# A change to a kernel

A Trainium2 kernel in raw Bass. Each change is traced through the code before it is run; then its result is given, and at the end why.

## The inputs

From the reference program:

~~~python
D_MODEL = 1024
BATCH = 1
SEQ = 512
DEPTH = 2
GRID_W = 64
CTX_LEN = 256
HEAD_DIM = 64
D_MIX = D_MODEL
A_HEADS = D_MIX // (2 * HEAD_DIM)
A_DIM = A_HEADS * HEAD_DIM
B_Q_HEADS = D_MIX // (2 * HEAD_DIM)
B_KV_HEADS = max(1, B_Q_HEADS // 4)
B_Q_DIM = B_Q_HEADS * HEAD_DIM
B_KV_DIM = B_KV_HEADS * HEAD_DIM
C_HEADS = D_MIX // HEAD_DIM
C_DIM = C_HEADS * HEAD_DIM
EVEN_SPLITS = (3 * A_DIM, A_DIM, A_HEADS, A_HEADS, A_HEADS, A_HEADS, B_Q_DIM, B_KV_DIM, B_KV_DIM)
IN_EVEN = sum(EVEN_SPLITS)
IN_ODD = 3 * C_DIM
SHORT_CONV = 3
DELTA_CHUNK = 64
Q_BLOCK = 128
NA_ROWS_MAX = 8
NA_COLS = 16
ROPE_THETA = 10000.0
N_EXPERTS = 16
EXPERT_FF = D_MODEL
EC_CAPACITY = 2
N_EVEN = (DEPTH + 1) // 2
N_ODD = DEPTH // 2
EPS = 1e-6
F32 = jnp.float32
kernel_name = 'hybrid_deltanet_gqa_natten_ecmoe_dit'
~~~

The reference program's inputs, by name, type and shape:

~~~text
x: float32 [1, 512, 1024]
c: float32 [1, 1024]
ctx: float32 [1, 256, 1024]
c_ctx: float32 [1024]
ada_w: float32 [2, 1024, 6144]
ada_b: float32 [2, 6144]
ln1_g: float32 [2, 1024]
ln2_g: float32 [2, 1024]
even_w_in: float32 [1, 1024, 2848]
even_conv_w: float32 [1, 3, 1536]
even_a_log: float32 [1, 2, 8]
even_dt_bias: float32 [1, 2, 8]
even_out_norm_g: float32 [1, 64]
even_q_norm_g: float32 [1, 64]
even_k_norm_g: float32 [1, 64]
even_w_out: float32 [1, 1024, 1024]
odd_w_in: float32 [1, 1024, 3072]
odd_rpb: float32 [1, 16, 15, 31]
odd_w_out: float32 [1, 1024, 1024]
router_w: float32 [2, 1024, 16]
expert_w_gate: float32 [2, 16, 1024, 1024]
expert_w_up: float32 [2, 16, 1024, 1024]
expert_w_down: float32 [2, 16, 1024, 1024]
final_norm_g: float32 [1024]
~~~

## The kernel

This version passes the check below. Parts that the changes do not touch are left out, as marked.

~~~python
from contextlib import ExitStack
import numpy as np
import concourse.bass as bass
from concourse import mybir
from concourse.alu_op_type import AluOpType as ALU
ACT = mybir.ActivationFunctionType
AX = mybir.AxisListType.X
F32 = mybir.dt.float32
P = 128
D = 1024
KT = D // P
CTX, LAT = 256, 512
TOK = CTX + LAT
# ... lines 14 to 16 left out
AH = 8
# ... lines 18 to 21 left out
RING = 8
# ... lines 23 to 30 left out
MODROWS = ((0, 1), (4, 3), (2, 5))
# ... lines 32 to 51 left out
def bias_windows(rpb):
    q, wi = np.meshgrid(np.arange(128), np.arange(256), indexing="ij")
    out = []
    for j in (0, 1, 3):
        qc, qr = 16 * j + q // 8, q % 8
        kc, kr = 16 * j - 8 + wi // 8, wi % 8
        first = np.clip(qc - 8, 0, 48)
        near = (kc >= first) & (kc < first + 16)
# ... lines 60 to 64 left out
def lay_out(a):
# ... lines 66 to 73 left out
    for l in range(2):
        for r in range(3):
            for q in range(4):
                first = MODROWS[r][q // 2] * 1024 + q % 2 * 512
                adab[l, 32 * q:32 * q + 2, r] = a["ada_b"][l, first:first + 512]
# ... lines 79 to 112 left out
def build(nc, t, out):
    ctx = ExitStack()
    with ctx:
# ... lines 116 to 142 left out
        def region(first, words, pattern=None, **kw):
            assert first + words <= WORK, (first, words, WORK)
            ap = work[:, first:first + words]
            return ap.rearrange(pattern, **kw) if pattern else ap
        gb_rows = nc.dram_tensor("gb_rows", [32, TOK], F32, kind="Internal").ap()
# ... lines 148 to 151 left out
        mask_rows = nc.dram_tensor("mask_rows", [2 * NT, P, AH * P], F32, kind="Internal").ap()
        beta_rows = nc.dram_tensor("beta_rows", [2 * NT, P, AH * P], F32, kind="Internal").ap()
# ... lines 154 to 156 left out
        def add(kind, *args):
            stream.append((kind, args))
# ... lines 159 to 209 left out
        def ada_gates_pe(pe, l):
# ... lines 211 to 215 left out
            for g, (w, v) in enumerate(gates_of(l)):
# ... lines 217 to 223 left out
        def ada_finish_act(act, l):
            for g, (w, v) in enumerate(gates_of(l)):
# ... lines 226 to 276 left out
        def norm_act(act, n, tiles, junk, ctx_too, w, A, ready, by_tile=False):
# ... lines 278 to 280 left out
            for i, tt in enumerate(tiles):
# ... lines 282 to 576 left out
        def gqa_pe(pe):
# ... lines 578 to 581 left out
            def scores(n):
# ... lines 583 to 591 left out
                for e, bank, first, width in parts:
# ... lines 593 to 595 left out
                    mm = pe.matmul(ps[:, bank, col:col + width], QT[half(e), c, tt * P:(tt + 1) * P],
                                   KTB[half(e), first:first + width], start=True, stop=True)
# ... lines 598 to 696 left out
                    ada_rows_dve(dve, l, r, 7)
                if n == 5:
                    ada_finish_dve(dve, 0, (1,))
                turned(n)
                if n % 4 == 0 and n >= 4:
                    heads_out(n // 4 - 1)
            ada_rows_dve(dve, 1, 2, 7)
            heads_out(NT - 1)
        def gqa_act(act):
            def exponentials(n):
                if n >= 2:
                    act.wait_ge(gq_tr, exps(n - 1))
                i, at = 2 * (n % 2), 2 * n
                if short(n):
                    for e in range(2):
                        act.wait_ge(gq_max, at + e + 1)
                        nc.scalar.activation(PB[:, n % 2, e, 0:CTX], ps[:, 2 * e, 0:CTX], ACT.Exp, bias=NEGM[:, i + e:i + e + 1],
                                             accum_out=RSUM[:, at + e:at + e + 1]).then_inc(gq_exp, 1)
                    return
                act.wait_ge(gq_max, at + 1)
                nc.scalar.activation(PB[:, n % 2, 0, 0:512], ps[:, 0, :], ACT.Exp, bias=NEGM[:, i:i + 1],
                                     accum_out=RSUM[:, at:at + 1]).then_inc(gq_exp, 1)
                act.wait_ge(gq_max, at + 2)
                nc.scalar.activation(PB[:, n % 2, 1, :], SCORES[:, TOK:2 * TOK], ACT.Exp, bias=NEGM[:, i + 1:i + 2],
                                     accum_out=RSUM[:, at + 1:at + 2]).then_inc(gq_exp, 1)
                nc.scalar.activation(PB[:, n % 2, 0, 512:TOK], ps[:, 1, 0:256], ACT.Exp, bias=NEGM[:, i:i + 1],
                                     accum_out=RINV[:, at:at + 1]).then_inc(gq_exp, 1)
            def turned(n):
                act.wait_ge(gq_tr, exps(n, 2))
                if n >= 2:
                    act.wait_ge(gq_pv, n - 1)
                width = CTX if short(n) else 512
                nc.scalar.copy(PT[:, n % 2, 1, 0:width], ps[:, 4, 0:width]).then_inc(gq_pta, 1)
            def inverses(tt):
                act.wait_ge(hd_r, tt + 1)
                if tt >= 2:
                    act.wait_ge(gq_o, tt - 1)
                nc.scalar.copy(RBG[:, tt % 2, :], ps[:, 5, :]).then_inc(hd_rb, 1)
            exponentials(0)
            for n in range(PAIRS):
                if n + 1 < PAIRS:
                    exponentials(n + 1)
                turned(n)
                if n % 4 == 3:
                    inverses(n // 4)
        XS = region(16200, 2 * XW, "p (b n) -> p b n", b=2)
        CV = region(16200 + 2 * XW, 2 * XW, "p (b n) -> p b n", b=2)
        CC = region(7168, 3 * TOK, "p (b n) -> p b n", b=3)
        QKVT = region(20900, NT * 3 * 512, "p (t n) -> p t n", t=NT)
        cv_zero, cv_x, cv_c, cv_s, cv_tr, cv_outd, cv_outa = (sem(n) for n in (
            "cv_zero", "cv_x", "cv_c", "cv_s", "cv_tr", "cv_outd", "cv_outa"))
# ... lines 748 to 762 stand in the diff
            return max(batch[-1] + 1 for batch in DECAYS if n in batch)
        def first_decay(n):
            return min(batch[0] for batch in DECAYS if n in batch)
        def conv_pe(pe):
            def back(c):
                pe.wait_ge(cv_s, c + 1)
                if c < 2:
                    pe.wait_ge(gate_ok, c + 3)
                if c >= 2:
                    pe.wait_ge(cv_outd, c - 1)
                    pe.wait_ge(cv_outa, c - 1)
                b = 4 + 2 * (c % 2)
                for tt in range(NT):
                    bank, col = (b, (tt - CT) * P) if tt >= CT else (b + 1, tt * P)
                    tr = pe.transpose(ps[:, bank, col:col + P], CC[:, c % 3, tt * P:(tt + 1) * P], IDENT)
                tr.then_inc(cv_tr, 1)
            for c in range(CONV_TILES):
                if c >= 2:
                    pe.wait_ge(cv_x, c - 1)
                w = landed(pe, U_CONV + c).rearrange("p (k n) -> p k n", k=KT)
                b = 2 * (c % 2)
                if c < 2:
                    pe.wait_ge(gate_ok, c + 1)
                for k in range(KT):
                    pe.matmul(ps[:, b + 1, 0:CTX], w[:, k, :], A[:, k, 0:CTX], start=(k == 0), stop=(k == KT - 1))
                    mm = pe.matmul(ps[:, b, :], w[:, k, :], A[:, k, LO:LO + LAT], start=(k == 0), stop=(k == KT - 1))
                mm.then_inc(w_free, 1)
                if c >= 2:
                    back(c - 2)
            back(CONV_TILES - 2)
            back(CONV_TILES - 1)
        def conv_act(act):
            act.wait_ge(gq_pv, PAIRS)
            act.wait_ge(gq_o, NT)
            act.wait_ge(g_rows, 16)
            act.wait_ge(cv_zero, 1)
            for c in range(CONV_TILES + 3):
                if c < CONV_TILES:
                    act.wait_ge(w_free, U_CONV + c + 1)
                    if c >= 2:
                        act.wait_ge(cv_c, c - 1)
                    nc.scalar.copy(XS[:, c % 2, 1:1 + CTX], ps[:, 2 * (c % 2) + 1, 0:CTX])
                    nc.scalar.copy(XS[:, c % 2, 2 + CTX:2 + TOK], ps[:, 2 * (c % 2), :]).then_inc(cv_x, 1)
                if 1 <= c <= CONV_TILES:
                    m = c - 1
                    act.wait_ge(cv_c, m + 1)
                    if m >= 3:
                        act.wait_ge(cv_tr, m - 2)
                    nc.scalar.activation(CC[:, m % 3, 0:CTX], CV[:, m % 2, 0:CTX], ACT.Silu)
                    nc.scalar.activation(CC[:, m % 3, CTX:TOK], CV[:, m % 2, CTX + 1:TOK + 1], ACT.Silu).then_inc(cv_s, 1)
                    if c == CONV_TILES - 1:
                        dnorm_roots_act(act)
                if c >= 3:
                    m = c - 3
# ... lines 817 to 828 stand in the diff
            dve.wait_ge(g_rows, 16)
            for g in (0, 1 + CTX, XW - 1):
                last = nc.vector.memset(XS[:, :, g:g + 1], 0.0)
            last.then_inc(cv_zero, 1)
            for c in range(CONV_TILES + 2):
                if c < CONV_TILES:
                    dve.wait_ge(cv_x, c + 1)
                    if c >= 2:
                        dve.wait_ge(cv_s, c - 1)
                    y, x, n = CV[:, c % 2, 0:XW - 2], XS[:, c % 2, :], XW - 2
                    step(nc.vector.tensor_scalar(y, x[:, 0:n], CW[:, c, 0:1], None, ALU.mult))
                    step(nc.vector.scalar_tensor_tensor(y, x[:, 1:n + 1], CW[:, c, 1:2], y, ALU.mult, ALU.add))
                    nc.vector.scalar_tensor_tensor(y, x[:, 2:n + 2], CW[:, c, 2:3], y, ALU.mult, ALU.add).then_inc(cv_c, 1)
                if c >= 2:
                    m = c - 2
                    dve.wait_ge(cv_tr, m + 1)
                    nc.vector.tensor_copy(QKVT[:, CT:NT, m * P:(m + 1) * P],
                                          ps[:, 4 + 2 * (m % 2), :].rearrange("p (t n) -> p t n", n=P)).then_inc(cv_outd, 1)
                if c == CONV_TILES - 2:
                    dnorm_sums_dve(dve)
                elif c == CONV_TILES - 1:
                    dnorm_roots_dve(dve, step)
                    dnorm_scale_dve(dve, 0)
                elif c >= CONV_TILES:
                    dnorm_scale_dve(dve, c - CONV_TILES + 1)
        ORDER = [(0, 0), (1, 1), (1, 0), (0, 1), (2, 0), (5, 1), (3, 0), (4, 1), (4, 0), (3, 1), (5, 0), (2, 1)]
        RUNS = [(0, 4), (4, 6), (6, 12)]
        FIRST = 4
        def heads(first, n=P):
            return region(first, 8 * n, "p (h n) -> p h n", h=8)
        WX = ring_t[:, :].rearrange("p (s h n) -> p s h n", s=8, h=8)
        RMS = [region(0, 4096, "p (s h n) -> p s h n", s=4, h=8), WX[:, 4:8]]
        GT = region(19288, 1024, "p (t n) -> p t n", t=2)
        EBS = [heads(4096), heads(5120), heads(6144), heads(19288)]
        VLO = region(7168, 1024, "p (m n) -> p m n", m=32)
        NB = region(8192, 1024, "p (c r) -> p c r", c=32)
        T64S = [H[:, 0:2, 0:512].rearrange("p t (h n) -> p t h n", h=8)] + [
            region(first, 1024, "p (t h n) -> p t h n", t=2, h=8) for first in (4096, 8192)]
        WB = region(9216, 1024, "p (i c) -> p i c", i=32)
        VUP = region(10240, 1024, "p (m n) -> p m n", m=32)
        OUTER = region(11264, 256)
        KTR = region(16200, NT * 512, "p (t q n) -> p t q n", t=NT, q=4)
        S = region(30504, 1024, "p (d q n) -> p d q n", d=2, q=4)
        DO = heads(31528, HD)
        ATB = region(5120, 2048, "p (b h n) -> p b h n", b=2, h=8)
        RR, VN = heads(7168, HD), heads(7680, HD)
        KTL = region(10240, 1024, "p (b h n) -> p b h n", b=2, h=8)
        DSS = region(20312, 96 * 3, "p (w n) -> p w n", w=3)
        DSILU = region(20600, 1)
        def DJ(tt):
            return H[:, 2 + 2 * (tt % 2):4 + 2 * (tt % 2), 0:512]
        def RM(g):
# ... lines 881 to 888 left out
        row_land, tile_out = ([sem(f"{n}{b}") for b in range(4)] for n in ("row_land", "tile_out"))
        tile_in = [sem(f"tile_in{b}") for b in range(2)]
        (dn_e, dn_rb, dn_t, dn_kt, dn_qt, dn_rm, dn_eye, dn_v, dn_wd, dn_lp, dn_la, dn_ld, dn_cp, dn_cd, dn_ktl, dn_ok, dn_ra) = (
# ... lines 892 to 905 left out
        def cp(what, i):
            first = 5 * i if first_of(i) else 5 * i - 2
            return {"ks": first + 1, "qs": first + 2, "x": 5 * i + 3, "sm": 5 * i + (4 if last_of(i) else 6),
# ... lines 909 to 964 left out
        def prep_pe(pe, g):
# ... lines 966 to 969 left out
            elif g == 2:
                pe.wait_ge(dn_ok, FIRST)
            for t_, tt in enumerate(GROUPS[g]):
# ... lines 973 to 978 left out
            for t_, tt in enumerate(GROUPS[g]):
# ... lines 980 to 1066 left out
                mm = pe.matmul(ps[:, 2 + i % 2, q * P:(q + 1) * P], qtr(tt)[:, q, :], S[:, d, q, :], start=True, stop=True)
            mm.then_inc(dn_cp, 1)
        def chunks_pe(pe, lo, hi):
            g = RUNS.index((lo, hi))
            pe.wait_ge(dn_la, lv(VAB_, g, 1))
            if g == 2:
                pe.wait_ge(dn_ld, lv2(VAB_, 1))
            if g < 2:
                pe.wait_ge(dn_rm, 8 * (g + 2))
            chunk_first_pe(pe, lo)
            for i in range(lo, hi):
                tt, d = ORDER[i]
                pe.wait_ge(dn_cd, cd("rr", i))
                if i >= 1:
                    pe.wait_ge(dn_cd, cd("vn", i - 1))
                for h in range(8):
                    mm = pe.matmul(ps[:, 4, h * HD:(h + 1) * HD], WX[:, w_slot(tt, d), h, :], RR[:, h, :],
                                   start=True, stop=True)
                mm.then_inc(dn_cp, 1)
                if i + 1 < hi:
                    chunk_first_pe(pe, i + 1)
                pe.wait_ge(dn_cd, cd("vn", i))
                pe.wait_ge(dn_ktl, i + 1)
                if i >= 1:
                    pe.wait_ge(dn_cd, cd("s", i - 1))
                for q in range(4):
                    mm = pe.matmul(ps[:, 5, q * P:(q + 1) * P],
                                   KTL[:, i % 2, 2 * q:2 * q + 2, :].rearrange("p h n -> p (h n)"),
                                   VN[:, 2 * q:2 * q + 2, :].rearrange("p h n -> p (h n)"), start=True, stop=True)
                mm.then_inc(dn_cp, 1)
                pe.wait_ge(tile_in[i % 2], 16 * (i // 2 + 1))
                for h in range(8):
                    mm = pe.matmul(ps[:, 6 + i % 2, h * HD:(h + 1) * HD], attn(i, h), VN[:, h, :],
                                   start=True, stop=True)
                mm.then_inc(dn_cp, 1)
        def dn_pe(pe):
            prep_pe(pe, 0)
            prep_pe(pe, 1)
            levels_pe(pe, 0)
            chunks_pe(pe, *RUNS[0])
            prep_pe(pe, 2)
            levels_pe(pe, 1)
            chunks_pe(pe, *RUNS[1])
            levels_pe(pe, 2, lambda: [yt_pe(pe, n) for n in range(2)])
            chunks_pe(pe, *RUNS[2])
        def pack_act(act, g):
            for s in range(4):
                act.wait_ge(dn_rm, muls(g, s) - 4)
                for b in range(4):
                    r = slice(32 * b, 32 * b + 32)
                    last = nc.scalar.copy(packed(s)[r], RM(g)[r, s, :, 32 * b:32 * b + 32])
# ... lines 1118 to 1125 stand in the diff
            last.then_inc(dn_e, 1)
        def decay_exp_act(act, n):
            act.wait_ge(dn_e, first_decay(n) + n + 1)
            nc.scalar.activation(DECAY(n), DECAY(n), ACT.Exp, scale=-1.0).then_inc(dn_e, 1)
        def turned_act(act, n):
            g, t_ = n // 2, n % 2
            tt = GROUPS[g][t_]
            act.wait_ge(dn_t, 4 * g + t_ + 1)
            nc.scalar.copy(KTR[:, tt].rearrange("p q n -> p (q n)"), ps[:, gram_bank(t_, 0), :]).then_inc(dn_kt, 1)
            nc.scalar.copy(QKVT[:, tt, 0:512], ps[:, gram_bank(t_, 0) + 1, :]).then_inc(dn_qt, 1)
        def pair_psum(rows, bank, d):
            return ps[rows, bank, d * 256:d * 256 + 256].rearrange("p (h n) -> p h n", h=8)
        def diag(v, s):
            return v.rearrange("p (t d h) n -> p d t h n", t=2, d=2)[:, s]
        def levels_act(act, g):
            t64 = T64S[g]
            act.wait_ge(dn_v, 3 * g + 2)
            if g == 1:
                act.wait_ge(tile_out[0], spilled(0, 3))
            w = WX[:, w_slots(g):w_slots(g) + 4].rearrange("p (t d) h n -> p d t h n", d=2)
            for b in range(2):
                r = slice(32 * b, 32 * b + 32)
                nc.scalar.copy(t64[r, :, :, 32 * b:32 * b + 32], diag(VLO, 0)[r])
                r = slice(64 + 32 * b, 96 + 32 * b)
                nc.scalar.copy(t64[r, :, :, 32 * b:32 * b + 32], diag(VUP, 1)[r])
            if g < 2:
                act.wait_ge(tile_out[3], spilled(3, g + 2))
            for t_ in range(2):
                act.wait_ge(dn_lp, lp(GT_, g, t_))
                if g < 2:
                    nc.scalar.activation(GT[96:128, t_, :], ps[96:128, LBANK[t_][1], :], ACT.Copy, scale=-1.0)
                nc.scalar.activation(GT[32:64, t_, :], ps[32:64, LBANK[t_][0], :], ACT.Copy, scale=-1.0).then_inc(dn_la, 1)
            act.wait_ge(dn_zero, g // 2 + 1)
            for t_ in range(2):
                act.wait_ge(dn_lp, lp(V32_, g, t_))
                if g < 2:
                    nc.scalar.copy(w[64:96, 0, t_, :, 96:128], pair_psum(slice(64, 96), LBANK[t_][1], 0))
                    nc.scalar.copy(t64[64:96, t_, :, 32:64], pair_psum(slice(64, 96), LBANK[t_][1], 1))
                    nc.scalar.copy(w[96:128, 1, t_, :, 64:96], pair_psum(slice(96, 128), LBANK[t_][1], 1))
                nc.scalar.copy(w[0:32, 0, t_, :, 32:64], pair_psum(slice(0, 32), LBANK[t_][0], 0))
                nc.scalar.copy(t64[32:64, t_, :, 0:32], pair_psum(slice(32, 64), LBANK[t_][0], 0))
                nc.scalar.copy(w[32:64, 1, t_, :, 0:32], pair_psum(slice(32, 64), LBANK[t_][0], 1)).then_inc(dn_la, 1)
            for t_ in range(2):
                for d in range(2 if g < 2 else 1):
                    act.wait_ge(dn_lp, lp(G64_, g, t_, d))
                    last = nc.scalar.activation(g64(g, 2 * t_ + d)[64:128].rearrange("p h n -> p (h n)"),
                                                ps[64:128, LBANK[t_][d], :], ACT.Copy, scale=-1.0)
                last.then_inc(dn_la, 1)
            for t_ in range(2):
                act.wait_ge(dn_lp, lp(VAB_, g, t_, 0))
                last = nc.scalar.copy(w[0:64, 0, t_, :, 64:128], ps[0:64, LBANK[t_][0], :].rearrange("p (h n) -> p h n", h=8))
                if g < 2:
                    act.wait_ge(dn_lp, lp(VAB_, g, t_, 1))
                    last = nc.scalar.copy(w[64:128, 1, t_, :, 0:64],
                                          ps[64:128, LBANK[t_][1], :].rearrange("p (h n) -> p h n", h=8))
                last.then_inc(dn_la, 1)
        def dn_act(act):
            turned_act(act, 0)
            turned_act(act, 1)
            pack_act(act, 0)
            turned_act(act, 2)
            turned_act(act, 3)
            pack_act(act, 1)
            levels_act(act, 0)
            turned_act(act, 4)
            turned_act(act, 5)
            pack_act(act, 2)
            levels_act(act, 1)
            act.wait_ge(dn_v, 8)
            for n in range(2):
                gated_square(act, n)
            gated_roots(act, 0, 2)
            levels_act(act, 2)
        def prep_dve(dve, g, step):
            for s in range(4):
                n = 4 * g + s
# ... lines 1202 to 1208 stand in the diff
                n = 4 * g + s
                dve.wait_ge(row_land[n % 4], 16 * (g + 1))
                e = EB(n).rearrange("p (b e) n -> p b e n", e=2)
                nc.vector.tensor_tensor(e, gram_view(s // 2, 1), e, ALU.mult).then_inc(dn_rm, 1)
        class Inverse:
            def __init__(self, dve, g, step):
                self.g, self.step, self.done = g, step, 0
                dve.wait_ge(dn_ra, g + 1)
                dve.wait_ge(dn_eye, 2 * (g + 1))
                blocks = H[:, 4:6, 0:512].rearrange("p t (m c) -> p c t m", c=32)
                step(nc.vector.transpose(NB.rearrange("p c (t m) -> p c t m", t=2), blocks))
            def steps(self, count):
                for j in range(self.done, min(self.done + count, 31)):
                    k = 31 - j
                    o = OUTER[:, 0:k * (j + 1)].rearrange("p (i c) -> p i c", i=k)
                    self.step(nc.vector.tensor_tensor(o, bc(NB[:, j + 1:32, j:j + 1], [P, k, j + 1]),
                                                      bc(WB[:, j:j + 1, 0:j + 1], [P, k, j + 1]), ALU.mult))
                    self.step(nc.vector.tensor_tensor(WB[:, j + 1:32, 0:j + 1], WB[:, j + 1:32, 0:j + 1], o, ALU.subtract))
                    self.done = j + 1
            def end(self):
                self.steps(31)
                nc.vector.transpose(VLO.rearrange("p m c -> p c m"), WB.rearrange("p i c -> p c i")).then_inc(dn_v, 1)
                nc.vector.transpose(VUP.rearrange("p m i -> p i m"), WB).then_inc(dn_v, 1)
        def levels_zero_dve(dve, g):
            if g == 1:
                dve.wait_ge(tile_out[0], spilled(0, 3))
            nc.vector.memset(T64S[g][0:32, :, :, 32:64], 0.0)
            nc.vector.memset(T64S[g][96:128, :, :, 0:32], 0.0).then_inc(dn_v, 1)
        def levels_dve(dve, stage):
            g, t64 = 2, T64S[2]
            w = WX[:, w_slots(g):w_slots(g) + 4].rearrange("p (t d) h n -> p d t h n", d=2)
            if stage == V32_:
                dve.wait_ge(dn_zero, g // 2 + 1)
            for t_ in range(2):
                dve.wait_ge(dn_lp, lp(stage, g, t_))
                if stage == GT_:
                    nc.vector.tensor_scalar(GT[96:128, t_, :], ps[96:128, LBANK[t_][1], :], -1.0, None, ALU.mult) \
                        .then_inc(dn_ld, 1)
                elif stage == V32_:
                    nc.vector.tensor_copy(w[64:96, 0, t_, :, 96:128], pair_psum(slice(64, 96), LBANK[t_][1], 0))
                    nc.vector.tensor_copy(t64[64:96, t_, :, 32:64], pair_psum(slice(64, 96), LBANK[t_][1], 1))
                    nc.vector.tensor_copy(w[96:128, 1, t_, :, 64:96], pair_psum(slice(96, 128), LBANK[t_][1], 1)) \
                        .then_inc(dn_ld, 1)
                elif stage == G64_:
                    nc.vector.tensor_scalar(g64(g, 2 * t_ + 1)[64:128].rearrange("p h n -> p (h n)"),
                                            ps[64:128, LBANK[t_][1], :], -1.0, None, ALU.mult).then_inc(dn_ld, 1)
                else:
                    nc.vector.tensor_copy(w[64:128, 1, t_, :, 0:64],
                                          ps[64:128, LBANK[t_][1], :].rearrange("p (h n) -> p h n", h=8)).then_inc(dn_ld, 1)
        def col(v):
            return bc(v.unsqueeze(2), [P, 8, HD])
# ... lines 1260 to 1312 left out
        def dn_dve(dve, step):
# ... lines 1314 to 1335 left out
            def beside(i):
                if i < 8:
                    gated_gain(dve, step, i - 2)
                elif i == 9:
                    gated_sums(dve, 2)
                elif i == 10:
# ... lines 1342 to 1352 left out
        def eye_pool(pool, g):
# ... lines 1354 to 1358 left out
            first = flat[:, 0:32]
            nc.gpsimd.memset(bass.AP(first.tensor, first.offset, [first.ap[0], [33, 32]]), 1.0).then_inc(dn_eye, 1)
        def decay_pool(pool, n):
            tt, d = PREP[n]
            pool.wait_ge(dn_e, decays_to(n) + n + 1)
            if n >= 1:
                pool.wait_ge(tile_out[0], 16 * n)
            beta = GB[:, tt, d, 1, :].rearrange("p (t h) -> p t h", t=2)
            nc.gpsimd.tensor_tensor(BETA, DECAY(n), bc(beta.unsqueeze(3), [P, 2, 4, P]), ALU.mult).then_inc(dn_rb, 1)
            mask = AMASK[:, d, :].unsqueeze(1).unsqueeze(1)
            nc.gpsimd.tensor_tensor(DECAY(n), DECAY(n), bc(mask, [P, 2, 4, P]), ALU.mult).then_inc(dn_rb, 1)
        def levels_pool(pool, g):
            pool.wait_ge(dn_v, 3 * g + 2)
            pool.wait_ge(dn_zero, g // 2 + 1)
            pool.wait_ge(dn_eye, 2 * min(g + 2, 3))
            w = WX[:, w_slots(g):w_slots(g) + 4].rearrange("p (t d) h n -> p d t h n", d=2)
            for b in range(4):
                r = slice(32 * b, 32 * b + 32)
                for d in range(2):
                    last = nc.gpsimd.tensor_copy(w[r, d, :, :, 32 * b:32 * b + 32], diag((VUP, VLO)[d], d)[r])
            last.then_inc(dn_wd, 1)
        def keys_pool(pool, i):
            tt, d = ORDER[i]
            if first_of(i):
                g = [lo for lo, _ in RUNS].index(i)
                pool.wait_ge(dn_la, lv(VAB_, g, 1))
                if g == 2:
                    pool.wait_ge(dn_ld, lv2(VAB_, 1))
            if i >= 2:
                pool.wait_ge(dn_cp, cp("sm", i - 2))
            k = QKVT[:, tt, 512:1024].rearrange("p (h n) -> p h n", h=8)
            nc.gpsimd.tensor_tensor(KTL[:, i % 2], k, col(v4(EK)[:, tt, d, :]), ALU.mult).then_inc(dn_ktl, 1)
        def zero_pool(first):
            nc.gpsimd.memset(ring_t[:, first * 1024:(first + 4) * 1024], 0.0).then_inc(dn_zero, 1)
        def dn_pool(pool):
            pool.wait_ge(masks_in, 32)
            for n in range(2 * NT):
                decay_pool(pool, n)
            pool.wait_ge(cv_c, CONV_TILES)
            nc.gpsimd.memset(S.rearrange("p d q n -> p (d q n)"), 0.0)
            pool.wait_ge(cv_tr, CONV_TILES)
            pool.wait_ge(tile_out[3], 16 * 2 * NT)
            eye_pool(pool, 0)
            zero_pool(0)
            eye_pool(pool, 1)
            levels_pool(pool, 0)
            for i in range(4):
                keys_pool(pool, i)
            eye_pool(pool, 2)
            levels_pool(pool, 1)
            keys_pool(pool, 4)
            keys_pool(pool, 5)
            pool.wait_ge(dn_lp, lp(G64_, 1, 1, 1))
            zero_pool(4)
            levels_pool(pool, 2)
            for i in range(6, 12):
                keys_pool(pool, i)
        yb_in = sem("yb_in")
        def grouped_turned(sp):
            sp.wait_ge(dn_lp, lp(VAB_, 2, 1, 1))
            sp.wait_ge(gq_o, NT)
            for tt in range(NT - 1):
                sp.dma_start(YT[:, tt, 0:4, :].rearrange("p k n -> p (k n)"), YC[:, tt, 512:1024]).then_inc(yb_in, 16)
# ... lines 1422 to 1449 stand in the diff
                    sp.wait_ge(dn_lp, lp(V32_, 0, 1))
                sp.dma_start(EB(n), mask_rows[n].rearrange("p (h n) -> p h n", h=8)).then_inc(row_land[n % 4], 16)
            def betas(g):
                for s in range(4):
                    sp.dma_start(RM(g)[:, s], beta_rows[4 * g + s].rearrange("p (h n) -> p h n", h=8)).then_inc(rm_in[g % 2], 16)
            def spill(n):
                sp.wait_ge(dn_rm, muls(n // 4, n % 4))
                sp.dma_start(attn_rows[n], EB(n).rearrange("p h n -> p (h n)")).then_inc(tile_out[n % 4], 16)
            def spill_group(g):
                for n in range(4 * g, 4 * g + 4):
                    spill(n)
                for n in range(4 * g, 4 * g + 4):
                    sp.wait_ge(tile_out[n % 4], spilled(n % 4, g + 1))
                    if g < 2:
                        decay(n + 4)
            def back(i):
                if i >= 2:
                    sp.wait_ge(dn_cp, cp("av", i - 2))
                to = ATB[:, i % 2].rearrange("p h n -> p (h n)").rearrange("p (t n) -> p t n", t=2)
                if i < FIRST:
                    to = H[:, 2 + 2 * (i % 2):4 + 2 * (i % 2), 0:512]
                sp.dma_start(to, attn_rows[PREP.index(ORDER[i])].rearrange("p (t n) -> p t n", t=2)) \
                    .then_inc(tile_in[i % 2], 16)
            sp.wait_ge(w_free, U_CONV + CONV_TILES)
            sp.wait_ge(tile_out[0], 16 * 2 * NT)
            sp.wait_ge(tile_out[3], 16 * 2 * NT)
            betas(0)
            for n in range(4):
                decay(n)
            betas(1)
            spill_group(0)
            spill_group(1)
            sp.wait_ge(dn_lp, lp(G64_, 0, 1, 1))
            betas(2)
            sp.wait_ge(dn_la, lv(VAB_, 0, 1))
            for i in range(FIRST):
                back(i)
            spill_group(2)
            for i in range(FIRST, 12):
                if i == 8:
                    grouped_turned(sp)
                back(i)
            sp.wait_ge(dn_cp, cp("x", 9))
            stream_units(sp, U_OUT0 + 4, U_OUT0 + 8)
            sp.wait_ge(dn_cp, cp("x", 10))
            stream_units(sp, U_OUT0 + 2, U_OUT0 + 3)
            sp.wait_ge(dn_cp, cp("av", 10))
            sp.dma_start(YT[:, NT - 1, 0:4, :].rearrange("p k n -> p (k n)"), YC[:, NT - 1, 512:1024]).then_inc(yb_in, 16)
            sp.wait_ge(dn_cp, cp("x", 11))
        og_ok, yt_tr, yt_ok, h_back, h_late, op_mm, op_ok, op_x = (sem(n) for n in (
            "og_ok", "yt_tr", "yt_ok", "h_back", "h_late", "op_mm", "op_ok", "op_x"))
# ... lines 1501 to 1503 left out
        def finished(n):
            return max(i for i, (tt, _) in enumerate(ORDER) if tt == YORDER[n]) + 1
# ... lines 1506 to 1553 left out
        def outproj0_pe(pe):
# ... lines 1555 to 1575 left out
            for j in range(2 * NT):
                if j < 4:
                    half_products(j, range(4, KT))
                elif j < 2 * NT - 1:
# ... lines 1580 to 1722 left out
        def route_act(act, l):
            root_table(act)
            for n, tt in enumerate(routed_tiles(l)):
# ... lines 1726 to 1793 left out
        LATE = [region(first, 2 * D, "p (j n) -> p j n", j=2) for first in (15360, 17408)] + [
# ... lines 1795 to 1823 left out
        NPAIR = NE // 2
# ... lines 1825 to 1933 left out
        def rows_sync(sp, l):
# ... lines 1935 to 1938 left out
            for n, i in enumerate(tiles):
# ... lines 1940 to 1967 left out
        def landings(l, p, i, u0):
            n = 24 * p + i
            s = n % SLOTS[l]
            first = u0 // RING + 3 * NPAIR * l if s < 8 else 3 if s < 12 else 6
            return first + n // SLOTS[l] + 1
# ... lines 1973 to 2117 left out
        def moe_dve(dve, l, u0, step):
# ... lines 2119 to 2151 left out
            for p in range(NPAIR):
# ... lines 2153 to 2180 left out
                elif l == 0:
# ... lines 2182 to 2288 left out
        def oproj_pe(pe):
# ... lines 2290 to 2308 left out
            for i, m in enumerate(VTILES):
                for side in range(2):
                    if side == 0:
                        if i >= 2:
                            pe.wait_ge(o_da, KT + i - 1)
                        elif i == 0:
                            pe.wait_ge(o_ac, KT)
                    elif i >= 2:
# ... lines 2317 to 2331 left out
        def oproj_act(act):
# ... lines 2333 to 2335 left out
            for i, m in enumerate(VTILES):
# ... lines 2337 to 2343 left out
        def oproj_dve(dve):
# ... lines 2345 to 2353 left out
            for i, m in enumerate(VTILES):
# ... lines 2355 to 2360 left out
        def oatt_pe(pe):
            pe.wait_ge(o_da, KT + len(VTILES))
            pe.wait_ge(o_ac, KT + len(VTILES))
            def scores(n):
# ... lines 2365 to 2368 left out
                for first, col in ((0, 0), (CTX + j * P, CTX)):
                    for e in range(2):
                        mm = pe.matmul(ps[:, b + e, col:col + 256], QO[half(e), c, j * P:(j + 1) * P],
                                       KO[half(e), c, first:first + 256], start=True, stop=True)
# ... lines 2373 to 2513 left out
            root_table(act)
            for i in range(LT):
                act.wait_ge(h_add, BACK0 + 8 * (NPAIR - 1) + 2 * i + 2)
                if i >= 2:
                    act.wait_ge(sq_ok, 3 * NT + LT + i - 1)
                nc.scalar.activation(OJUNK[:, i % 2, :], H[:, CT + i, :], ACT.Square, accum_out=stat_t[:, i:i + 1]) \
                    .then_inc(sq_ok, 1)
            act.wait_ge(sq_ok, 3 * NT + 2 * LT)
            nc.scalar.activation(stat_t[:, 8:8 + LT], stat_t[:, 0:LT], ACT.Sqrt, bias=EPSC, scale=1.0 / D).then_inc(rt_ok, 1)
        def final_dve(dve):
            dve.wait_ge(rt_ok, 2 * NT + LT + 2)
            dve.wait_ge(fin_in, 16)
            nc.vector.reciprocal(stat_t[:, 16:16 + LT], stat_t[:, 8:8 + LT]).then_inc(rc_ok, 1)
            dve.wait_ge(rc_ok, 2 * NT + LT + 2)
            for i in range(LT):
                nc.vector.scalar_tensor_tensor(FIN[:, i, :], H[:, CT + i, :], stat_t[:, 16 + i:17 + i], FING,
                                               ALU.mult, ALU.mult).then_inc(end_ok, 1)
        block = ctx.enter_context(nc.Block())
        def stream_units(sp, lo, hi):
            for u in range(lo, hi):
                kind, args = stream[u]
                if u >= RING:
                    sp.wait_ge(w_free, u - RING + 1)
                slot, sig = ring[:, u % RING, :], w_land[u % RING]
                if kind == "ada":
                    l, n = args
                    sp.dma_start(slot, ada_unit(l, n)[0]).then_inc(sig, 16)
                    if (l, n) == (0, 10):
                        sp.dma_start(rows_t[:, :], t["adab"][0]).then_inc(rows_in, 16)
                    if (l, n) == (0, 20):
                        sp.wait_ge(head_ss, NT)
                        sp.dma_start(GROW, t["adab"][0][:, 1024:1536]).then_inc(rows_in, 16)
                    if (l, n) == (0, 4):
                        sp.dma_start(H[:, 0:CT, :], t["ctx"].rearrange("(t p) d -> p t d", p=P)).then_inc(x_in, 16)
                        sp.dma_start(H[:, CT:NT, :], t["x"].rearrange("(t p) d -> p t d", p=P)).then_inc(x_in, 16)
                elif kind == "blk":
                    b, k2 = args
                    N = 2 * WIDTH[b]
                    sp.dma_start(slot[:, 0:N], t[("wrest", "wq", "wz")[b]][k2]).then_inc(sig, 16)
                    if (b, k2) == (0, 3):
                        sp.dma_start(MSUM, t["masks"].rearrange("p (d n) -> p d n", d=2)) \
                            .then_inc(masks_in, 16)
                        for dst, name in ((DTB, "dt_bias"), (ALOG, "a_log"), (GO, "go")):
                            sp.dma_start(dst, t[name].partition_broadcast(P)).then_inc(qtp_load, 16)
                        sp.dma_start(GAIN[:, 0:512].rearrange("p (h d) -> p h d", d=HD),
                                     t["gq"].partition_broadcast(P).unsqueeze(1).broadcast_to([P, 8, HD])).then_inc(qtp_load, 16)
                        sp.dma_start(GAIN[:, 512:640].rearrange("p (h d) -> p h d", d=HD),
                                     t["gk"].partition_broadcast(P).unsqueeze(1).broadcast_to([P, 2, HD])).then_inc(qtp_load, 16)
                        sp.dma_start(ROPE, t["rope"].rearrange("p (t w c) -> p t w c", t=LT, w=2)).then_inc(qtp_load, 16)
                        sp.dma_start(CW, t["cw"].rearrange("p (c w) -> p c w", w=3)).then_inc(qtp_load, 16)
                        sp.dma_start(SEL, t["sel"].rearrange("p (s m) -> p s m", s=8)).then_inc(consts_in, 16)
                elif kind == "conv":
# ... lines 2566 to 2571 stand in the diff
                    sp.dma_start(slot, t[kind][args[0]]).then_inc(sig, 16)
        @block.sync
        def _(sp):
            sp.dma_start(base_t[:, :], t["base"]).then_inc(consts_in, 16)
# ... lines 2576 to 2582 stand in the diff
            moe_sync(sp, 0)
            sp.wait_ge(mp["x_free"], 24 * NPAIR)
            stream_units(sp, U_MOE[0], len(stream))
            rows_sync(sp, 1)
            moe_sync(sp, 1)
            for i in range(LT):
                sp.wait_ge(end_ok, i + 1)
                sp.dma_start(out[i * P:(i + 1) * P, :], FIN[:, i, :]).then_inc(all_out, 16)
            sp.wait_ge(all_out, 16 * LT)
        @block.tensor
        def _(pe):
            pe.wait_ge(s_silu, 1)
            for n in range(0, 16, 2):
                landed(pe, ada_at(0, n))
                landed(pe, ada_at(0, n + 1))
                ada_matmuls(pe, 0, n, 4)
                ada_matmuls(pe, 0, n + 1, 4)
            pe.wait_ge(consts_in, 16)
            ada_finish_pe(pe, 0, (0,))
            norm_pe(pe, "n1_0", range(NT), XN, True)
            proj_pe(pe)
            btrans_pe(pe)
            gqa_pe(pe)
            pe.wait_ge(gq_exp, exps(PAIRS))
            pe.wait_ge(hd_rb, NT)
            ada_gates_pe(pe, 0)
            conv_pe(pe)
            dn_pe(pe)
            outproj0_pe(pe)
            pick_pe(pe, 0)
            moe_pe(pe, 0, U_MOE[0])
            odd_pe(pe)
            pick_pe(pe, 1)
            moe_pe(pe, 1, U_MOE[1])
        @block.vector
        def _(dve):
            step = Chain(dve, dve_step)
            nc.vector.memset(EPSC, EPS)
            nc.vector.memset(ONE, 1.0).then_inc(dve_eps, 1)
            nc.vector.memset(A[:, :, CTX:LO], 0.0)
            nc.vector.memset(A[:, :, LO + LAT:AW], 0.0)
            def modulation(dve):
                ada_rows_dve(dve, 0, 0, 4)
                ada_finish_dve(dve, 0, (0,))
            norm_rows_dve(dve, "n1_0", range(NT), XN)
            modulation(dve)
            norm_dve(dve, "n1_0", 0, A)
            proj_dve(dve)
            gates_logs_dve(dve, step)
            bnorm_dve(dve, step)
            btrans_dve(dve)
            gqa_dve(dve, step)
# ... lines 2635 to 2668 left out
        def _(pool):
# ... lines 2670 to 2675 left out
            pool.dma_start(gb_rows, ROWT[0:32, :]).then_inc(g_rows, 16)
# ... lines 2677 to 2689 left out
            pool.dma_start(FING, t["fin_g"].partition_broadcast(P)).then_inc(fin_in, 16)
# ... lines 2691 to 2701 left out
~~~

## The check

Each version is built for the chip and then run in the instruction-level simulator with its race detector on. The run must end, and the outputs must be finite and agree with the reference within bounds. A version can fail by a data race, a semaphore race, a deadlock, NaN or inf, wrong values, a read of memory that it has not written, or a refusal by the build. The simulator fills memory that was never written with NaN and refuses most reads of bytes that still belong to an earlier tile.

## Change 1, to the kernel above

~~~diff
--- before.py
+++ after.py
@@ -748,15 +748,16 @@
         GROUPS = [(0, 1), (2, 5), (3, 4)]
         PREP = [(tt, d) for pair in GROUPS for tt in pair for d in range(2)]
         AMASK = region(11520, 256, "p (d n) -> p d n", d=2)
-        DECAYS = [range(0, 5), range(5, 9), range(9, 12)]
-        ABS_AT = {0: (0, 1), 1: (2, 3, 4), 4: (5, 6), 5: (7, 8), 7: (9,), 8: (10, 11)}
-        EXP_AT = {1: DECAYS[0], 5: DECAYS[1], 8: DECAYS[2]}
-        DECAY_AT = [0, 1, 2, 3, 4, 0, 1, 3, 4, 0, 1, 2]
+        DECAYS = [range(0, 3), range(3, 5), range(5, 8), range(8, 10), range(10, 12)]
+        DECAYS_AT = {0: 0, 1: 1, 3: 2, 5: 3, 7: 4}
+        DECAY_AT = [0, 1, 2, 3, 4, 0, 1, 2, 3, 4, 0, 1]
         DECAY_BUFS = [region(first, 1024, "p (t h n) -> p t h n", t=2, h=4) for first in (9472, 10496)] + [
             H[:, 2 * i:2 * i + 2, 0:512].rearrange("p t (h n) -> p t h n", h=4) for i in range(3)]
         BETA = region(19288, 1024, "p (t h n) -> p t h n", t=2, h=4)
         dc_in = sem("dc_in")
         rm_in = [sem(f"rm_in{b}") for b in range(2)]
+        decay_in = [dc_in, rm_in[1]]
+        IN_B = 32 * sum(len(batch) for batch in DECAYS[1::2])
         def DECAY(n):
             return DECAY_BUFS[DECAY_AT[n]]
         def decays_to(n):
@@ -817,12 +818,15 @@
                     act.wait_ge(cv_tr, m + 1)
                     nc.scalar.copy(QKVT[:, 0:CT, m * P:(m + 1) * P],
                                    ps[:, 5 + 2 * (m % 2), 0:CTX].rearrange("p (t n) -> p t n", n=P)).then_inc(cv_outa, 1)
-                for n in ABS_AT.get(c, ()):
-                    decay_act(act, n)
-                for n in EXP_AT.get(c, ()):
-                    decay_exp_act(act, n)
+                if c in DECAYS_AT:
+                    b = DECAYS_AT[c]
+                    act.wait_ge(decay_in[b % 2], 32 * sum(len(batch) for batch in DECAYS[b % 2:b + 1:2]))
+                    for n in DECAYS[b]:
+                        decay_act(act, n)
+                    for n in DECAYS[b]:
+                        decay_exp_act(act, n)
                 if c == CONV_TILES - 2:
-                    act.wait_ge(tile_out[3], 16 * (DECAYS[1][-1] + 1))
+                    act.wait_ge(tile_out[3], 16 * (DECAYS[3][-1] + 1))
                     dnorm_act(act)
         def conv_dve(dve, step):
             dve.wait_ge(gq_pv, PAIRS)
@@ -1118,8 +1122,6 @@
             last.then_inc(dn_ra, 1)
         def decay_act(act, n):
             tt, d = PREP[n]
-            if n in [batch[0] for batch in DECAYS]:
-                act.wait_ge(dc_in, 32 * decays_to(n))
             for h in range(8):
                 e = DECAY(n)[:, h // 4, h % 4, :]
                 last = nc.scalar.activation(e, e, ACT.Abs, bias=GB[:, tt, d, 0, h:h + 1], scale=-1.0)
@@ -1202,7 +1204,7 @@
                 if s % 2 == 0:
                     dve.wait_ge(dn_t, 4 * g + s // 2 + 3)
                 if s == 0:
-                    dve.wait_ge(rm_in[g % 2], 64 * (g // 2 + 1))
+                    dve.wait_ge(rm_in[g % 2], 64 * (g // 2 + 1) + (IN_B if g == 1 else 0))
                 r = RM(g)[:, s].rearrange("p (b e) n -> p b e n", e=2)
                 nc.vector.tensor_tensor(r, gram_view(s // 2, 0), r, ALU.mult).then_inc(dn_rm, 1)
             for s in range(4):
@@ -1422,28 +1424,31 @@
             sp.wait_ge(dn_cp, cp("x", 5))
             stream_units(sp, U_OUT0, U_OUT0 + 1)
             stream_units(sp, U_OUT0 + 3, U_OUT0 + 4)
-        def decays_in(sp, batch):
-            for n in batch:
+        def decays_in(sp, b):
+            for n in DECAYS[b]:
                 tt, d = PREP[n]
                 for half in range(2):
                     first = 16 * d + 4 * half
-                    sp.dma_start(DECAY(n)[:, half], gb_rows[first:first + 4, tt * P:(tt + 1) * P].partition_broadcast(P))                         .then_inc(dc_in, 16)
+                    sp.dma_start(DECAY(n)[:, half], gb_rows[first:first + 4, tt * P:(tt + 1) * P].partition_broadcast(P)) \
+                        .then_inc(decay_in[b % 2], 16)
         def decays_first(sp):
             sp.wait_ge(gq_pv, PAIRS)
             sp.wait_ge(gq_o, NT)
             sp.dma_start(AMASK, t["masks"].rearrange("p (d n) -> p d n", d=2)).then_inc(masks_in, 16)
             sp.wait_ge(g_rows, 16)
-            decays_in(sp, DECAYS[0])
-        def decays_sync(sp):
-            for b, batch in enumerate(DECAYS):
-                for n in batch:
-                    sp.wait_ge(dn_rb, 2 * n + 1)
-                    sp.dma_start(beta_rows[n].rearrange("p (t h n) -> p t h n", t=2, h=4), BETA).then_inc(tile_out[0], 16)
-                    sp.wait_ge(dn_rb, 2 * n + 2)
-                    sp.dma_start(mask_rows[n].rearrange("p (t h n) -> p t h n", t=2, h=4), DECAY(n)).then_inc(tile_out[3], 16)
-                if b + 1 < len(DECAYS):
-                    sp.wait_ge(tile_out[3], 16 * (batch[-1] + 1))
-                    decays_in(sp, DECAYS[b + 1])
+            decays_in(sp, 0)
+            decays_in(sp, 1)
+        def decays_out(sp, b):
+            if b == len(DECAYS) - 1:
+                sp.wait_ge(tile_out[3], 16 * (DECAYS[b - 1][-1] + 1))
+            for n in DECAYS[b]:
+                sp.wait_ge(dn_rb, 2 * n + 1)
+                sp.dma_start(beta_rows[n].rearrange("p (t h n) -> p t h n", t=2, h=4), BETA).then_inc(tile_out[0], 16)
+                sp.wait_ge(dn_rb, 2 * n + 2)
+                sp.dma_start(mask_rows[n].rearrange("p (t h n) -> p t h n", t=2, h=4), DECAY(n)).then_inc(tile_out[3], 16)
+            if b + 2 < len(DECAYS):
+                sp.wait_ge(tile_out[3], 16 * (DECAYS[b][-1] + 1))
+                decays_in(sp, b + 2)
         def dn_sync(sp):
             def decay(n):
                 if n == 11:
@@ -2566,6 +2571,8 @@
                     sp.dma_start(slot, t["wconv"][args[0]]).then_inc(sig, 16)
                     if args[0] == 7:
                         decays_first(sp)
+                    elif args[0] == 9:
+                        decays_out(sp, 0)
                 elif kind in ("wout0", "wout1", "wv"):
                     sp.dma_start(slot, t[kind][args[0] * P:(args[0] + 1) * P, :]).then_inc(sig, 16)
                 else:
@@ -2576,7 +2583,8 @@
             sp.dma_start(cT, t["cT"]).then_inc(small_in, 16)
             sp.dma_start(lnT_t[:, :], t["lnT"]).then_inc(small_in, 16)
             stream_units(sp, 0, U_OUT0)
-            decays_sync(sp)
+            for b in range(1, len(DECAYS)):
+                decays_out(sp, b)
             dn_sync(sp)
             stream_units(sp, U_OUT0 + 1, U_OUT0 + 2)
             rows_sync(sp, 0)
~~~

### Trace

1. The hunks, in order.
   - `DECAYS` goes from three batches to five: 0-2, 3-4, 5-7, 8-9, 10-11. `ABS_AT`/`EXP_AT` become `DECAYS_AT` (c = 0, 1, 3, 5, 7), and `DECAY_AT` is renumbered. `decay_in = [dc_in, rm_in[1]]` and `IN_B` are new.
   - `conv_act`: wait, all Abs, then all Exp of a batch in one trip. The wait on `tile_out[3]` before `dnorm_act` now uses `DECAYS[3]`.
   - `decay_act` loses its `dc_in` wait.
   - `prep_dve`: the wait on `rm_in[1]` for g = 1 is raised by `IN_B`.
   - `decays_in` takes a batch number and a semaphore by parity. `decays_first` loads batches 0 and 1. `decays_sync` becomes `decays_out(sp, b)`.
   - `stream_units`: `decays_out(sp, 0)` after conv unit 9.
   - Sync block: `decays_out` for b = 1 to 4 after the stream.

2. Slots. `DECAY_AT` is 0,1,2 | 3,4 | 0,1,2 | 3,4 | 0,1. `decays_first` writes buffers 0 to 4 with n = 0 to 4, the same five buffers at the same place as before. Batch 2 reuses batch 0's buffers, batch 3 reuses batch 1's, and batch 4 reuses two of batch 2's. Buffers 0 and 1 cover words 9472 to 11520. `CC` starts at 7168 and takes 3 × 768 = 2304 words, so it ends at 9472. `AMASK` starts at 11520. No new overlap appears.

3. Is a buffer reloaded while still in use? `decays_out(sp, b)` issues its spills after `dn_rb` reaches 2n+1 and 2n+2, then waits `tile_out[3]` at `16 * (DECAYS[b][-1] + 1)` before `decays_in(sp, b + 2)`.
   - b = 0: wait 48, and three mask spills have been issued.
   - b = 1: wait 80, and five have been issued.
   - b = 2: wait 128, and eight have been issued.
   Each wait equals everything issued so far, so it cannot pass on a later DMA's early partial increments. The Trainium skill says only the full count of 16 per DMA shows that all its data landed, and these waits ask for exactly that. Pool's BETA product, which also reads `DECAY(n)`, is counted in `dn_rb` 2n+1, below the 2n+2 waited for. Reuse is ordered.

4. ACT's landing waits, `32 * sum(... DECAYS[b % 2:b + 1:2])`:
   - b = 0: `dc_in` 96, from 3 × 2 DMAs × 16.
   - b = 1: `rm_in[1]` 64.
   - b = 2: `dc_in` 192.
   - b = 3: `rm_in[1]` 128.
   - b = 4: `dc_in` 256.
   Could batch 2's increments satisfy the wait for 96? They are issued after `tile_out[3]` reaches 48, which needs Pool's products, which need the Exps that follow ACT's wait. Batch 4 comes after 128, behind ACT's 192 in the same way. Batch 3 comes after 80, behind ACT's 64. Batches 0 and 1 are in flight together, but on different semaphores. No wait has two possible sets of increments.

5. The shared `rm_in[1]`. `IN_B` = 32 × (2 + 2) = 128. `betas(1)` adds 4 × 16 = 64, a total of 192. DVE waits `64 * (1 // 2 + 1) + 128` = 192 for g = 1. `betas(1)` is issued after SP has waited `tile_out[3]` at 16 × 12, which lies behind ACT's wait for 128. For g = 0 and g = 2 the semaphore is `rm_in[0]`, with 64 and 128 unchanged. This closes.

6. `dn_e` counts. For a batch from f to l the count starts at 2f. After Abs n it is f+n+1, which is what `decay_exp_act` waits for through `first_decay(n) + n + 1`. After Exp n it is l+1+n+1, which is Pool's `decays_to(n) + n + 1`. Check n = 3: 6 from batch 0, 2 Abs, 1 Exp = 9, and Pool waits 5 + 3 + 1 = 9. Check n = 11: 20 + 2 + 2 = 24, and Pool waits 12 + 11 + 1 = 24. The wait removed from `decay_act` is replaced by the batch wait in front of the loop, earlier on the same queue.

7. Does SP hang at conv unit 9? Its weight DMA is issued first, after `w_free` ≥ U_CONV + 2. `decays_out(sp, 0)` then needs `dn_rb` 1 to 6.
   - ACT c = 0 needs `w_free` U_CONV + 1, `cv_zero`, and `dc_in` 96, whose DMAs went out at unit 7.
   - Pool needs `masks_in` 32, whose second part went out in `decays_first` at unit 7.
   - Pool n = 1 waits `tile_out[0]` at 16, and SP issues beta spill 0 once `dn_rb` is 1. Pool n = 2 follows likewise.
   Nothing here needs units 10 or 11.

8. Units 10 and 11. Unit 11 waits `w_free` U_CONV + 4, so PE c = 3. That needs `cv_x` 2 and `back(0)`, hence ACT c = 1 up to its Silu. ACT c = 1 ends with batch 1, loaded at unit 7. ACT c = 3 waits for batch 2, issued during unit 9's stop. ACT c = 5 waits for batch 3, issued in `decays_out(1)` after the stream. The units between the last conv unit and `U_OUT0`, if any, are left out. The replaced code already required the stream to end before ACT's Abs at c = 4, so c = 5 asks for no earlier end.

9. Later trips. ACT c = 7 needs batch 4, issued by `decays_out(2)` after spills 5 to 7, which depend on ACT c = 3. `decays_out(3)` needs ACT c = 5. `decays_out(4)` needs c = 7, which stands before ACT's wait at `CONV_TILES - 2`. `A_HEADS` gives 3 × 512 = 1536 conv columns, so twelve tiles and a wait at c = 10. ACT there waits 16 × 10 = 160, reached by spills 8 and 9. There is no cycle.

10. Could the wait for 160 be met by spill 10 or 11 instead? `decays_out(4)` begins with `sp.wait_ge(tile_out[3], 160)`, so those two are issued only after the count is full. When `dnorm_act` starts, only n = 10 and 11 may be outstanding, in buffers 0 and 1. Before the change, 9 to 11 were outstanding in 0, 1 and 2, so the H rows of buffer 2 are now free as well. The body of `dnorm_act` and DVE's waits in `dnorm_sums_dve` are left out, but the live set has only shrunk.

11. Earlier use of `BETA`. Pool now writes it after ACT c = 0 rather than c = 1. With `XW` = 771, as three zero columns at 0, 1 + CTX and XW - 1 imply, `CV` ends at 16200 + 3084 = 19284, below 19288. `QKVT` starts at 20900, above 20312. Earlier attention tenants are behind ACT's `gq_pv` and `gq_o` waits. Whether gate work of the left-out lines reads these words after ACT c = 0 is not printed. Correction to step 7's scope: that is a memory question, not a progress one.

12. Data and operands. `gb_rows` is complete through SP's `g_rows` wait before batch 0. Each n has its own DRAM row in `beta_rows` and `mask_rows`, read back only after both totals of 192. Engines, shapes and access patterns are those of the former instructions. New names are defined ahead of use, and `decays_to` remains for Pool.

13. Weighing. The riskiest new accesses are the reload of buffers 0 to 2 from inside the stream, closed by `sp.wait_ge(tile_out[3], 16 * (DECAYS[b][-1] + 1))`, and the shared `rm_in[1]`, closed by the total of 192. What remains is the unseen earlier tenant of `BETA`. No printed line leads to a failure, so the forecast is a pass.

Verdict before the run: it passes the check (chance of passing: 86 in 100).

### Result

The version passed the check.

## Why change 1 passed

A near version failed with a semaphore race:

~~~text
SemaphoreRace: Activation (I-14476) waits for semaphore $182 tile_out3 >= 160, which can be met by SP (I-367) (incremented it to 144), SP (I-371) (incremented it to 160) and also by SP (I-367) (incremented it to 144), SP (I-371) (incremented it to 160), SP (I-379) (incremented it to 192): on hardware the wait may pass after either.
~~~

From that version to this one:

~~~diff
--- before.py
+++ after.py
@@ -1440,4 +1440,6 @@
             decays_in(sp, 1)
         def decays_out(sp, b):
+            if b == len(DECAYS) - 1:
+                sp.wait_ge(tile_out[3], 16 * (DECAYS[b - 1][-1] + 1))
             for n in DECAYS[b]:
                 sp.wait_ge(dn_rb, 2 * n + 1)
~~~

The easiest place to break is ACT's raised wait before `dnorm_act`, `act.wait_ge(tile_out[3], 16 * (DECAYS[3][-1] + 1))`, which is 160. It means that mask spills 0 to 9 have landed. Spills 10 and 11 increment the same semaphore, and ACT runs batch 4 at c = 7, so its wait at c = 10 does not hold them back.

The near version lacks only the two lines that make SP wait for 160 at the head of the last `decays_out`. Its message names SP increments to 144 (I-367) and 160 (I-371) as one way to meet the wait, and the same two with one to 192 (I-379) as another. By the count of 16 per spill these are spills 8, 9 and 11.

The rule is in the message, and the Trainium skill's DMA page agrees: engines finish independently, so a later DMA's partial increments can fill an earlier one's count. ACT could then pass with spill 9 unfinished, whose source is `DECAY(9)`, buffer 4 in H. That `dnorm_act` overwrites it is likely, its body being left out.

Here SP issues spills 10 and 11 only after 160, when all ten earlier spills are complete. The landing waits hold because `decay_in` alternates two semaphores by batch parity.

The trace in hindsight. The forecast was right. Step 10 decided it: it asked whether spill 10 or 11 could meet the wait for 160 and closed it with the very line the near version lacks. Step 13 ranked the buffer reload and the shared `rm_in[1]` above that wait, though the near run failed there.

The counts recompute: 96, 64, 192, 128 and 256 for ACT's landing waits, 128 + 64 = 192 for DVE, 9 and 24 for `dn_e`.

Steps 8, 10 and 11 left points to unprinted lines: the rest of the stream, the body of `dnorm_act`, and any earlier user of the `BETA` words. The pass settles these for the simulator; no run shows them on a chip.

To carry over. When a change moves a wait on a shared DMA semaphore to a new batch boundary, check that any later DMA on that semaphore is ordered after that wait or after the increments it counts, for example because the issuing queue itself waits for that same count first.
